# A change to a kernel

A Trainium2 kernel in raw Bass. Each change is traced through the code before it is run; then its result is given, and at the end why.

## The inputs

From the reference program:

~~~python
D_MODEL = 1024
BATCH = 1
SEQ = 512
DEPTH = 2
GRID_W = 64
CTX_LEN = 256
QBLK = 128
ROPE_THETA = 10000.0
EPS = 1e-6
POOL_GROUPS = 4
POOL_CH = 64
POOL_DIM = POOL_GROUPS * POOL_CH
POOL_WINDOWS = (2, 4, 8, 16)
HEAD_DIM = 64
GQA_HEADS = 12
GQA_KV_HEADS = 4
GQA_GROUP = GQA_HEADS // GQA_KV_HEADS
GQA_Q_DIM = GQA_HEADS * HEAD_DIM
GQA_KV_DIM = GQA_KV_HEADS * HEAD_DIM
L0_IN = POOL_DIM + GQA_Q_DIM + 2 * GQA_KV_DIM
L0_MIX = POOL_DIM + GQA_Q_DIM
MLA_HEADS = 8
MLA_NOPE = 64
MLA_ROPE = 32
MLA_QK = MLA_NOPE + MLA_ROPE
MLA_V = 64
MLA_Q_LORA = 384
MLA_KV_LORA = 256
NA_HEADS = 8
NA_HEAD_DIM = 64
NA_DIM = NA_HEADS * NA_HEAD_DIM
NA_ROWS = 8
NA_COLS = 16
L1_IN = MLA_Q_LORA + MLA_KV_LORA + MLA_ROPE + 3 * NA_DIM
L1_MIX = MLA_HEADS * MLA_V + NA_DIM
FFN_DIM = -(-8 * D_MODEL // (3 * 256)) * 256
DEPTH_2 = 1
N_HEADS = D_MODEL // HEAD_DIM
N_MOBA = N_HEADS // 4
N_FOX = (N_HEADS - N_MOBA) // 2
N_DIL = N_HEADS - N_MOBA - N_FOX
N_ALIBI = N_MOBA + N_DIL
def setup_inputs(seed=0):
    out = dict(first_inputs(seed))
    for name, value in second_inputs(seed + 1).items():
        if name != "x":
            out[name + "_2"] = value
    return out
def setup_inputs(seed=0):
    import zlib
    import numpy as np
    out = dict(_drawn_inputs(seed))
    spreads = {}
    factors = {'l0_norm_mix': 3.039,
     'l0_pool_scale': 3.076,
     'l0_q_gain': 8.0,
     'l0_k_gain': 8.0,
     'l1_norm_mix': 6.691,
     'l1_mla_q_a_gain': 8.0,
     'l1_mla_kv_a_gain': 4.081,
     'l1_mla_q_gain': 8.0,
     'l1_mla_k_gain': 8.0,
     'l1_na_q_gain': 8.0,
     'l1_na_k_gain': 8.0,
     'l1_na_rpb': 8.0,
     'attn_norm_2': 2.983,
     'q_gain_2': 6.324,
     'k_gain_2': 6.273,
     'out_gain_2': 37.494,
     'mlp_norm_2': 10.606}
    for name, (base, spread) in spreads.items():
        noise = np.random.default_rng([zlib.crc32(name.encode()), seed]).standard_normal(out[name].shape)
        drawn = base * np.exp(spread * noise) if base else spread * noise
        out[name] = jnp.asarray(drawn.astype(out[name].dtype))
    for name, factor in factors.items():
        out[name] = (out[name] * factor).astype(out[name].dtype)
    return out
~~~

## The kernel

This version passes the check below. Parts that the changes do not touch are left out, as marked.

~~~python
from contextlib import ExitStack
import numpy as np
import concourse.bass as bass
from concourse import mybir
ALU = mybir.AluOpType
ACT = mybir.ActivationFunctionType
F32 = mybir.dt.float32
F32R = mybir.dt.float32r
AX_X = mybir.AxisListType.X
P = 128
D = 1024
KD = D // P
# ... lines 13 to 32 left out
def shape_tables():
    p = np.arange(P)
    same64 = (p[:, None] // HD == p[None, :] // HD)
    mats = np.zeros((P, 7, P), np.float32)
# ... lines 37 to 62 left out
    for g, w in enumerate(POOL_W):
        for lo_t, n in ((0, TX), (TX, TC)):
            t = np.arange(n)
            cnt = np.clip(t - w // 2 + w, 0, n) - np.clip(t - w // 2, 0, n)
# ... lines 67 to 90 left out
def build(nc, A, out):
    with ExitStack() as ctx:
        def sb(name, shape, dt=F32):
            return ctx.enter_context(nc.sbuf_tensor(name, shape, dt))
        def sem(name):
            return ctx.enter_context(nc.semaphore(name))
# ... lines 97 to 111 left out
        mats = sb("mats", [P, 6, P])
# ... lines 113 to 117 left out
        cs = sb("cs", [P, KD, 32])
# ... lines 119 to 127 left out
        G = [ctx.enter_context(nc.psum_tensor(f"G{i}", [P, 1024], F32)) for i in range(4)]
# ... lines 129 to 133 left out
        af, bf = plain_a[:], plain_b[:]
        def part(base, at, *dims):
            n = int(np.prod(dims))
            v = base[:, at:at + n]
            if len(dims) == 1:
                return v
            return v.rearrange("p (a b) -> p a b", a=dims[0])
        ident, ones_d, blk64, ones_q, ones_kv, rot64 = (mats[:, i, :] for i in range(6))
        halves = vrow[:, 0, :]
        q0T, k0T = part(bf, 0, 6, T), part(bf, 6 * T, 2, T)
        PB = 8 * T
        UPW = 8 + TX + 8 + 8 + TC + 8
        upad, ptmp = part(bf, PB, 2, UPW), part(bf, PB + 2 * UPW, 2, UPW)
        dT = part(bf, PB + 4 * UPW, 2, T)
        nrm0, rsm0 = part(bf, PB + 2 * T, T), part(bf, PB + 3 * T, 6, P)
        v0 = part(vreg, 0, 6, GKV * HD)
        nqT, nkT = part(bf, 0, 4, TX), part(bf, 4 * TX, 4, T)
        nv = part(bf, 5120, 6, NAH * HD)
        ckvn, cqn = part(bf, 8192, 2, T), part(bf, 9728, 3, TX)
        mqT, mkT = part(af, 0, MH, TX), part(af, MH * TX, MH, T)
        o1 = part(af, 10240, 4, TX)
        mvx, mvc = part(bf, 10240, 4, 512), part(vreg, 0, 2, 512)
        tab_a, tab_b = part(af, 4096, 4, 768), part(af, 0, 4, 512)
        namask, rpb_rows = ssq[:], arow[:].rearrange("p a b -> p (a b)").rearrange("p (a b) -> p a b", a=4)
        ot12, nrm2 = rope, vreg[:, 1024:1024 + TX]
        craw = part(vreg, 0, 3, TX)
        krbuf = ssq
        invb, invt = ssq[:, 0:TX], stat[:, 2, 0:16]
        krr, krsq = part(ssq, 0, 6, MROPE), part(ssq, 192, 6, MROPE)
        krt = [part(ssq, 384 + 128 * i, 4, MROPE) for i in range(2)]
        krb, krs = ssq[:, 640:646], ssq[:, 648:654]
        tcos, tsin = (part(rope[:, 0, :], 128 * i, 4, MROPE) for i in range(2))
        rgain = [rope[:, 0, 256 + MROPE * i:256 + MROPE * i + MROPE] for i in range(2)]
        cosg = [part(rope[:, 1, :], 256 * i, 4, MROPE) for i in range(2)]
        sing = [part(rope[:, 1, :], 256 * i + 128, 4, MROPE) for i in range(2)]
        wkv1 = rt[:].rearrange("p a b -> p (a b)")
        kvraw = part(bf, 5120, 2, T)
        q2T, k2T, v2 = part(bf, 0, 8, TX), part(bf, 4096, 8, TX), part(bf, 8192, 4, D)
        ot3 = part(af, 0, 2, TX)
        foxtab = af[:, 1024:1024 + 7680].rearrange("p (a b c) -> p a b c", a=3, b=2)
        slopetab = [rt, part(af, 8704, 2, TX)]
        band0, sel = part(af, 9728, TX), part(af, 10240, N_FOX, P)
        diag3, ssg3 = part(af, 11008, TX), part(af, 11520, TX)
# ... lines 177 to 182 left out
        nrm3 = part(bf, 4096, KD, TX)
        fhi = big_b[:, 0:4096].rearrange("p (k t) -> p k t", k=KD)
        flo = big_b[:, 4096:8192].rearrange("p (k t) -> p k t", k=KD)
        gsig = part(vreg, 0, 3, TX)
# ... lines 187 to 193 stand in the diff
            def __init__(self, tiles):
                self.tiles = tiles
            def __getitem__(self, at):
                return self.tiles[at[1]][:, at[2]]
# ... lines 198 to 224 left out
        plan = {}
        cnt = {"r": 0, "u": 0, "g": 0, "a": 0}
# ... lines 227 to 229 left out
        def use_ring(n_dmas=1):
            r = cnt["r"]
            cnt["r"] += 1
            before = ring_total[r - RING] if r >= RING else 0
            ring_total.append(before + 16 * n_dmas)
            return r
        def plan_unit(key, split=True, n_dmas=1, r=None):
# ... lines 237 to 239 left out
            if split:
                u = cnt["u"]
                cnt["u"] += 1
                unit_ring.append(r)
            plan[key] = (u, r, cnt["g"])
            cnt["g"] += 1
        def plan_aux(key, group=None):
            if group is None:
                group = cnt["g"]
                cnt["g"] += 1
            plan[key] = (cnt["a"], group)
            cnt["a"] += 1
            return group
        def plan_ada(l, i):
            for q in range(4):
                plan_unit(("ada", l, i, q), split=False)
                if q:
                    cnt["g"] -= 1
                    plan["ada", l, i, q] = plan["ada", l, i, q][:2] + (cnt["g"] - 1,)
# ... lines 259 to 262 left out
        for i in (1, 2):
            for q in range(4):
                plan["ada", 0, i, q] = (None, None, cnt["g"])
            cnt["g"] += 1
# ... lines 267 to 277 left out
        def plan_inputs(st, units, vts, sums, two=(), ada=(), deferred=None):
            seq = []
            open_group = None
            early = None
            for n in range(len(units) + 2):
                if n < len(units):
                    plan_unit((st, "U", n), True, 2 if n in two else 1, early)
                    early = None
                    seq.append(("U", n))
                if n == 1 and deferred is not None:
                    plan_aux(("spread", deferred), plan_aux(("norm", deferred)))
# ... lines 289 to 295 stand in the diff
                if n - 1 in vts:
                    plan_aux((st, "V", n - 1))
                    seq.append(("V", n - 1))
                if n - 1 in sums:
                    open_group = plan_aux((st, "S", n - 1), None if sums[n - 1]["start"] else open_group)
                    seq.append(("S", n - 1))
                if n - 2 in sums and sums[n - 2]["rope"]:
                    plan_aux((st, "R", n - 2))
                    seq.append(("R", n - 2))
            plan[st, "seq"] = seq
# ... lines 306 to 327 left out
        LAST_GAIN = (0, 3)
        ADA_IN0 = [LAST_GAIN, None] + [(0, 4 + i) for i in range(8)]
        ADA_WOUT0 = [(1, i) for i in range(7)]
        ADA_DOWN0 = [None] + [(1, 7 + i) for i in range(5)]
        plan_inputs("in0", L0_COLS, L0_V, S0, two=L0_Q, ada=ADA_IN0)
        plan_aux(("pool", 0))
        plan_aux(("pool", 1))
        def plan_square(key, ada=()):
            early = None
            n_dmas = 5 if key == ("wout", 0) else 1
            for m in range(KD):
                plan_unit(key + (m,), n_dmas=n_dmas, r=early)
                early = None
                if 0 < m <= len(ada) and ada[m - 1]:
                    plan_aux(("adaT",) + ada[m - 1])
                if m < len(ada) and ada[m]:
                    early = use_ring(n_dmas)
                    plan_ada(*ada[m])
# ... lines 346 to 460 left out
        class Pairs:
            def __init__(self, st, units, per, lag, banks, wide, spread):
# ... lines 463 to 469 left out
                for un in units:
# ... lines 471 to 474 left out
                    for g in range(len(groups)):
                        if g % 3 == 1:
                            n_dve += 1
                            self.by.append(("ptd", n_dve))
                        else:
                            n_act += 1
                            self.by.append(("pta", n_act))
                    self.act.append(n_act)
                    self.dve.append(n_dve)
                self.base.append(len(self.by))
# ... lines 485 to 489 left out
            def bank(self, key):
                b = self.use[key] % 2
                return G[3][:, 512 * b:512 * b + 512]
            def scores(self, n, h):
                b = 512 * (n % 2) if self.banks == 2 else 0
                return G[h][:, b:b + self.units[n]["w"]]
# ... lines 496 to 549 left out
            if 3 <= n < PA3.n + 3:
                PA3.take(("pv", n - 3))
        PH = {}
        def stage_sems(st, *names):
            for n in names:
# ... lines 555 to 561 stand in the diff
        stage_sems("norm5", "inv")
        stage_sems("latent", "hi", "lo")
        stage_sems("lat", "wkv", "cos", "gain", "table", "krsq", "step", "square", "ss", "std", "tok", "vcopy")
        stage_sems("att2", "rpb0", "rpb1", "mask", "table")
        stage_sems("fin", "x", "copy", "out")
# ... lines 567 to 587 left out
        stage_sems("att3", "slope", "foxtab", "cumrow", "foxrow", "rowfree", "square", "added", "gsum", "gcopy", "gstd",
# ... lines 589 to 593 left out
        def when(what, count):
            return PH[what], count + BASE.get(what, 0)
        def product_of(key, j=0):
            u, r, _ = plan[key]
            if r is None:
                return PH["set", "staged"], key[2]
# ... lines 600 to 609 left out
            eng.sem_inc(gfree[group_of(key) % 4], 1)
        def ps(key, n=T, rows=P):
            return G[group_of(key) % 4][0:rows, 0:n]
        block = ctx.enter_context(nc.Block())
        @block.sync
# ... lines 615 to 621 stand in the diff
                r = plan["ada", l, i, q][1]
                if r >= RING:
                    sp.wait_ge(raw_free[r % RING], r // RING)
                sp.dma_start(raw[:, r % RING].rearrange("p (a b) c -> p a (b c)", a=2),
                             w[:, 2 * q:2 * q + 2, 512 * i:512 * i + 512]).then_inc(landed[r % RING], 16)
            with nc.allow_non_contiguous_dma(reason="small vectors"):
                def rows_of(name, width=P):
                    return A[name].rearrange("(a p) -> a p", p=width)
                two = lambda name, w: A[name].rearrange("a (b p) -> (a b) p", p=w)
                sp.dma_start(ident, A["mats"][:, 0]).then_inc(PH["set", "cond"], 16)
                sp.wait_ge(*when(("set", "zero"), 1))
                for key, src in (("c", two("c", P)), ("c_ctx", rows_of("c_ctx"))):
                    sp.dma_start(vrow[VC[key]:VC[key] + KD, 1, :], src).then_inc(PH["set", "cond"], 16)
                for q in range(RING):
                    load_ada(0, 0, q)
                sp.dma_start(ones_d, A["mats"][:, 1]).then_inc(PH["set", "ones"], 16)
                for q in range(4):
                    load_staged(1, q)
                at = 0
                for name in ("l0_ada_b", "l0_norm_mix", "l0_norm_ffn", "l1_ada_b", "l1_norm_mix", "l1_norm_ffn"):
                    n = A[name].shape[0] // P
                    sp.dma_start(vrow[at:at + n, 0, :], rows_of(name)).then_inc(PH["set", "rows"], 16)
                    at += n
                for key, src in (("an2", two("attn_norm_2", P)),
# ... lines 646 to 648 left out
                                 ("q2", A["q_gain_2"].rearrange("a (b c) d -> (a b) (c d)", c=2)),
                                 ("k2", A["k_gain_2"].rearrange("a (b c) d -> (a b) (c d)", c=2))):
                    n = src.shape[0]
                    sp.dma_start(vrow[VC[key]:VC[key] + n, 1, :], src).then_inc(PH["set", "rows"], 16)
                for key, name in (("q0", "l0_q_gain"), ("k0", "l0_k_gain"), ("nq", "l1_na_q_gain"), ("nk", "l1_na_k_gain")):
                    for i in range(2):
                        sp.dma_start(vrow[VC[key]:VC[key] + 1, 1, HD * i:HD * i + HD],
                                     A[name].rearrange("(a p) -> a p", a=1)).then_inc(PH["set", "rows"], 16)
                for key, name in (("mq", "l1_mla_q_gain"), ("mk", "l1_mla_k_gain")):
                    sp.dma_start(vrow[VC[key]:VC[key] + 1, 1, 0:HD],
# ... lines 659 to 665 stand in the diff
                if r >= RING:
                    sp.wait_ge(raw_free[r % RING], r // RING + j)
                at = 0
                for src, width in blocks:
                    ins = sp.dma_start(raw[:, r % RING, 0:rows, at:at + width], src)
                    ins.then_inc(landed[r % RING], 16)
                    at += width
            def ada(l, i):
                for q in range(4):
                    load_ada(l, i, q)
# ... lines 676 to 684 stand in the diff
                def tile(m):
                    if key == ("wout", 0):
                        paired_rows(m)
                        return
                    load(plan[key + (m,)][1], [(w[:, :, P * m:P * m + P], P)], rows=rows)
                for m in range(KD):
                    if not (0 < m <= len(ada_groups) and ada_groups[m - 1]):
                        tile(m)
                    if m < len(ada_groups) and ada_groups[m]:
                        tile(m + 1)
                        ada(*ada_groups[m])
            def paired_rows(m):
                r = plan["wout", 0, m][1]
                cols = slice(P * m, P * m + P)
                heads = A["l0_w_out"][POOL_ROWS:, :].rearrange("(g h j p) n -> h p g j n", g=2, h=2, j=3)
                if r >= RING:
                    sp.wait_ge(raw_free[r % RING], r // RING)
                sp.dma_start(raw[:, r % RING, 0:2, :], columns("l0_w_out")[:, 0:2, cols]).then_inc(landed[r % RING], 16)
                for h in range(2):
                    for g in range(2):
                        sp.dma_start(raw[HD * h:HD * h + HD, r % RING, 2 + 3 * g:5 + 3 * g, :],
                                     heads[h][:, g, :, cols]).then_inc(landed[r % RING], 16)
            def relative_rows(t):
                with nc.allow_non_contiguous_dma(reason="small table"):
                    for head in (2 * t, 2 * t + 1):
                        for r in range(TX // GRID):
                            src = bass.AP(pad_dram.tensor, (head * 15 + 7 - r) * 47, [[1, 16], [47, 8], [1, 32]])
                            sp.dma_start(rpb_rows[16 * r:16 * r + 16, head % 4].rearrange("p (a b) -> p a b", a=8),
                                         src).then_inc(PH["att2", f"rpb{t % 2}"], 16)
            def square_matrix(name, l):
                w = columns(name) if len(A[name].shape) == 2 else A[name].rearrange("a (k p) n -> p (a k) n", p=P)
                r0 = plan["wout", l, 0][1]
                with sp.Fori(0, 2) as j:
                    for b in range(4):
                        load(r0 + b, [(w[:, :, bass.ds((j * 4 + b) * P, P)], P)], j)
            def ffn(l, ups, down, chunks):
                for c, (f0, nf) in enumerate(chunks):
                    r0 = plan["up", l, c, 0][1]
                    per = 4 // len(ups)
                    with sp.Fori(0, nf // per) as j:
# ... lines 725 to 731 left out
                    with sp.Fori(0, 2) as j:
# ... lines 733 to 738 left out
            sp.wait_ge(*when(("in0", "rotated"), 8))
            sp.dma_start(wkv1, wkv[:, 1, :]).then_inc(PH["lat", "wkv"], 16)
            inputs("in1", "l1_w_in", L1_COLS)
            for i, (w, width) in enumerate(((wq[:, 0], 768), (wq[:, 1], 768), (wq[:, 2], 768), (wkv[:, 0], 1024))):
                r = LATW[i]
                sp.wait_ge(raw_free[r % RING], r // RING)
                sp.dma_start(raw[:, r % RING].rearrange("p a b -> p (a b)")[:, 0:width],
# ... lines 746 to 748 left out
            for t in (2, 3):
                sp.wait_ge(*when(("att2", "table"), 2 * (t - 1)))
# ... lines 751 to 755 left out
            up2 = A["w_up_2"].rearrange("a (k p) n -> p (a k) n", p=P)
            down2 = A["w_down_2"].rearrange("a (k p) n -> p (a k) n", p=P)
            ffn(2, [up2], down2, FF2_CHUNKS)
            for t in range(4):
                sp.wait_ge(*when(("fin", "copy"), t + 1))
                sp.dma_start(out[0, P * t:P * t + P, :], ostage[:, t, :]).then_inc(PH["fin", "out"], 16)
            sp.wait_ge(*when(("fin", "out"), 64))
        @block.gpsimd
        def _(pool):
            pool.memset(vrow[:, 1, :], 0.0).then_inc(PH["set", "zero"], 1)
            pool.memset(cs[:], 0.0).then_inc(PH["set", "cszero"], 1)
# ... lines 767 to 769 left out
            with nc.allow_non_contiguous_dma(reason="small table"):
                pool.dma_start(zrow[0:NAH * 15, :], A["l1_na_rpb"].rearrange("h r c -> (h r) c")).then_inc(PH["set", "padrow"], 16)
            pool.wait_ge(*when(("set", "padrow"), 16))
            pool.tensor_copy(zpad[0:NAH * 15, 8:39], zrow[0:NAH * 15, ::-1]).then_inc(PH["set", "pad"], 1)
# ... lines 774 to 939 left out
        def _(act):
# ... lines 941 to 954 left out
            def ada(l, i):
                act.wait_ge(*product_of(("ada", l, i, 3)))
                turn = i + 12 * l
                if turn >= 2:
                    act.wait_ge(*auxiliary(("adaT", (turn - 2) // 12, (turn - 2) % 12)))
                key = ("ada", l, i, 3)
                release(act.activation(arow[:, turn % 2, :], G[group_of(key) % 4][:, 0:512], ACT.Copy), key)
# ... lines 962 to 1191 left out
            def ffn(l, chunks, ranges, last_i):
# ... lines 1193 to 1195 left out
                for c, (f0, nf) in enumerate(chunks):
# ... lines 1197 to 1200 left out
                    def gated_turn(j):
                        for b in range(4):
# ... lines 1203 to 1205 left out
                            if b % 2 == 0:
# ... lines 1207 to 1209 left out
                                act.activation(qr[:, b // 2, 0:n], G[g][:, 0:n], ACT.Silu).then_inc(PH[sems, "act"], 1)
# ... lines 1211 to 1246 left out
                    for m in range(KD):
# ... lines 1248 to 1251 left out
                        if l == 0 and last and m < len(ADA_DOWN0) and ADA_DOWN0[m]:
                            ada(*ADA_DOWN0[m])
# ... lines 1254 to 1258 left out
            act.dma_start(xtok[:, 0:4, :], A["x"].rearrange("a (t p) d -> p (a t) d", p=P)).then_inc(PH["set", "xload"], 16)
            act.dma_start(xtok[:, 4:6, :], A["ctx"].rearrange("a (t p) d -> p (a t) d", p=P)).then_inc(PH["set", "cload"], 16)
            act.wait_ge(*auxiliary("cond"))
            act.wait_ge(*when(("set", "cszero"), 1))
            act.activation(cs[:, :, 0], ps("cond")[:, 0:KD], ACT.Silu)
            act.activation(cs[:, :, 1], ps("cond")[:, KD:2 * KD], ACT.Silu).then_inc(PH["set", "silu"], 1)
# ... lines 1265 to 1270 left out
            for t in range(6):
                if t == 4:
                    act.wait_ge(*when(("set", "cload"), 16))
                ins = act.activation(bf[:, D * t:D * t + D], xtok[:, t, :], ACT.Square, accum_out=stat[:, 2, t:t + 1])
# ... lines 1275 to 1278 left out
            ada(0, 0)
            ada(0, 1)
# ... lines 1281 to 1285 left out
                act.sem_inc(PH["set", "xact"], 1)
            act.wait_ge(*auxiliary("vec"))
            act.dma_start(halves[0:12], A["mats"][0:12, 6]).then_inc(PH["set", "halves"], 16)
            ada(0, 2)
# ... lines 1290 to 1300 left out
            ada(*LAST_GAIN)
# ... lines 1302 to 1304 left out
            with nc.allow_non_contiguous_dma(reason="small vectors"):
                act.dma_start(rope[:], A["rope"][:, 0:2]).then_inc(PH["set", "tables"], 16)
                act.dma_start(dT, A["icnt"]).then_inc(PH["set", "icnt"], 16)
                act.dma_start(bfox[:], A["b_forget_2"].rearrange("a b -> b a")).then_inc(PH["set", "b"], 16)
                act.wait_ge(*when(("set", "poolz"), 1))
                for g in range(4):
                    o = HD * (g % 2)
                    act.dma_start(poolw[o:o + HD, g // 2, o:o + HD], A["l0_pool_w"][g]).then_inc(PH["set", "poolw"], 16)
# ... lines 1313 to 1318 stand in the diff
                return f
            inputs("in0", S0, L0_V, 12, {n: pool_tile(i) for i, n in enumerate(L0_POOL)}, ada_groups=ADA_IN0)
            for i in range(2):
                key = ("pool", i)
# ... lines 1323 to 1329 left out
            act.dma_start(rope[:, 0, 0:256], A["tokrope"]).then_inc(PH["lat", "cos"], 16)
            for i, name in enumerate(("l1_mla_q_gain", "l1_mla_k_gain")):
                act.dma_start(rgain[i], bass.AP(A[name].tensor, HD, [[0, P], [1, MROPE]])).then_inc(PH["lat", "gain"], 16)
# ... lines 1333 to 1341 left out
            act.dma_start(namask, A["namask"].rearrange("p a b -> p (a b)")).then_inc(PH["att2", "mask"], 16)
# ... lines 1343 to 1347 left out
            act.dma_start(band12[:], A["band"][:, 1:3, 0:TX]).then_inc(PH["set", "band"], 16)
# ... lines 1349 to 1367 left out
            act.dma_start(band0, A["band"][:, 0, 0:TX]).then_inc(PH["set", "tri"], 16)
            act.dma_start(sel[0:N_FOX], A["sel"]).then_inc(PH["set", "tri"], 16)
            act.dma_start(tri, A["band"][:, 3, 3 * P:4 * P]).then_inc(PH["set", "tri"], 16)
# ... lines 1371 to 1374 left out
        def _(pe):
            def take_group(g):
                if g >= 4:
                    pe.wait_ge(gfree[g % 4], g // 4)
            def unit(key, rhi, rlo, ranges, k_tiles=KD, j=0, h_ready=None, between={}):
# ... lines 1380 to 1383 left out
                for k in range(k_tiles):
                    if h_ready is not None:
                        pe.wait_ge(*when(h_ready[:2], k + 1 + (h_ready[2] if len(h_ready) > 2 else 0)))
                    for t0, w in ranges:
                        o = G[g % 4][:, t0:t0 + w]
# ... lines 1389 to 1395 left out
            def first_units(keys, ranges_of, h_ready, rhs=(hhi, hlo), order=range(KD), after=0, between={}):
                for key in keys:
                    _, r, g = plan[key]
                    pe.wait_ge(raw_free[r % RING], r // RING + 1)
                    take_group(g)
                steps = [(at, i) for at in range(KD - 2) for i in range(len(keys))]
                steps += [(at, i) for i in range(len(keys)) for at in range(KD - 2, KD)]
                for at, i in steps:
# ... lines 1404 to 1406 left out
                    for t0, w in ranges_of(i):
                        o = G[g % 4][:, t0:t0 + w]
# ... lines 1409 to 1415 left out
            def ada(l, i):
                g = plan["ada", l, i, 0][2]
                take_group(g)
                for q in range(4):
                    r = plan["ada", l, i, q][1]
                    pe.wait_ge(landed[r % RING], ring_total[r])
                    w = raw[:, r % RING].rearrange("p (a b) c -> p a (b c)", a=2)
                    for k in range(2):
                        cg = 2 * (q % 2) + k
# ... lines 1425 to 1430 stand in the diff
                key = ("ada", l, i, 3)
                pe.wait_ge(gfree[group_of(key) % 4], group_of(key) // 4 + 1)
                pe.wait_ge(*when(("set", "adasel"), 1))
                take_group(g)
                for b in range(4):
                    mm = pe.matmul(G[g % 4][:, 2 * b:2 * b + 2], arow[:, turn % 2, P * b:P * b + P], adasel[:],
                                   start=True, stop=True)
                aux(mm)
            def latent_rows():
# ... lines 1440 to 1443 left out
                for n in range(LAT + 2):
                    if n < LAT:
                        a, g = plan["lat", "rows", n]
                        take_group(g)
# ... lines 1448 to 1451 left out
                        for k, w in enumerate(weights):
                            for t0 in range(0, width, 512):
                                t1 = min(t0 + 512, width)
                                mm = pe.matmul(G[g % 4][:, t0:t1], x[:, k], w[:, t0:t1], start=k == 0,
                                               stop=k == len(weights) - 1)
                        aux(mm)
                    if n >= 2:
                        a, g = plan["lat", "turn", n - 2]
                        take_group(g)
                        pe.wait_ge(*when(("lat", "tok"), n - 1))
                        for h in range(MH):
                            mm = pe.transpose(G[g % 4][0:MQK, P * h:P * h + P], tokens_of(n - 2)[:, h], ident)
                        aux(mm)
            def latent_key_rows():
                a, g = plan["lat", "kr"]
                take_group(g)
                pe.wait_ge(*when(("in1", "kr"), 1))
                for t in range(6):
                    mm = pe.transpose(G[g % 4][:, MROPE * t:MROPE * t + MROPE], krbuf[HD:MQK, P * t:P * t + P],
# ... lines 1471 to 1474 left out
            def norm(i, n):
                a, g = plan["norm", i]
                pe.wait_ge(*when((f"res{i}", "ssq"), KD))
                take_group(g)
                for t in range(n // P):
                    mm = pe.matmul(G[g % 4][:, t:t + 1], ssq[:, P * t:P * t + P], ones_d[:, 0:1], start=True, stop=True)
                aux(mm)
                a, g = plan["spread", i]
                take_group(g)
                pe.wait_ge(*when((f"norm{i}", "diag"), 1))
                for t0 in range(0, n, 512):
                    w = min(512, n - t0)
                    mm = pe.matmul(G[g % 4][:, t0:t0 + w], ones_d, rsb[:, 0, t0:t0 + w], start=True, stop=True)
                aux(mm)
            def mean_squares(i):
                a, g = plan["norm", i]
                pe.wait_ge(*when((f"res{i}", "ssq"), KD))
                take_group(g)
                for t in range(4):
                    mm = pe.matmul(G[g % 4][:, t:t + 1], ssq[:, P * t:P * t + P], ones_d[:, 0:1], start=True, stop=True)
                aux(mm)
            def spread_roots(i):
                a, g = plan["spread", i]
                pe.wait_ge(*when((f"norm{i}", "diag"), 1))
                aux(pe.matmul(G[g % 4][:, 0:TX], ones_d, rsb[:, 0, 0:TX], start=True, stop=True))
            def late_norm(i):
                return {2: lambda: mean_squares(i), KD - 1: lambda: spread_roots(i)}
            def inputs(st, sums, vts, rhs, n_units, ranges_of, h_ready=None, deferred=None):
                vs = sorted(vts)
                for op, n in plan[st, "seq"]:
                    if op in ("A", "AT"):
                        if n != LAST_GAIN:
                            (ada if op == "A" else ada_turn)(*n)
                        continue
                    if op == "U":
                        if deferred is not None and n < 2:
# ... lines 1511 to 1518 stand in the diff
                    a, g = plan[st, op, n]
                    if op == "V":
                        i = vs.index(n)
                        pe.wait_ge(*when((st, "vcopy"), i + 1))
                        take_group(g)
                        tiles = 4 if st == "in2" else 6
                        for t in range(tiles):
                            mm = pe.transpose(G[g % 4][:, P * t:P * t + P], tmp[:, i % 2, P * t:P * t + P], ident)
                    elif op == "S":
                        it = sums[n]
                        pe.wait_ge(*when((st, "square"), it["s"] + 1))
                        if it["start"]:
                            take_group(g)
                        for t0 in range(0, it["n"], 512):
                            w = min(512, it["n"] - t0)
                            mm = pe.matmul(G[g % 4][:, t0:t0 + w], it["mat"], sq[:, it["s"] % 2, t0:t0 + w],
                                           start=it["start"], stop=it["stop"])
                    else:
                        it = sums[n]
                        pe.wait_ge(*when((st, "normed"), normed_before(sums, it["s"] + 1)))
                        take_group(g)
                        mm = pe.matmul(G[g % 4][:, 0:TX], rot64, it["dst"][:, 0:TX], start=True, stop=True)
# ... lines 1541 to 1561 left out
            def pair_turn(C, n, g):
# ... lines 1563 to 1569 left out
                for i, (h, j) in enumerate(C.groups[n][g]):
                    at = 512 * (u % 2) + P * i
                    mm = pe.transpose(G[2][:, at:at + P], C.probs(n, h)[:, P * j:P * j + P], ident)
# ... lines 1573 to 1659 left out
            def square(key, rhs, ranges, k_tiles=KD, ada_groups=(), first_ready=None):
                for m in range(KD):
                    unit(key + (m,), rhs[0], rhs[1], ranges, k_tiles=k_tiles, h_ready=first_ready if m == 0 else None)
                    if 0 < m <= len(ada_groups) and ada_groups[m - 1]:
                        ada_turn(*ada_groups[m - 1])
                    if m < len(ada_groups) and ada_groups[m]:
                        ada(*ada_groups[m])
            def wout(l, rhs, ranges):
                square(("wout", l), rhs, ranges, ada_groups=ADA_WOUT0 if l == 0 else ())
            def ffn(l, chunks, ranges, h_ready):
                per = 4 if l == 2 else 2
                tiles = 0
                for c, (f0, nf) in enumerate(chunks):
# ... lines 1673 to 1678 left out
                    elif c == 0:
# ... lines 1680 to 1696 left out
            aux(pe.transpose(G[g % 4][:, 0:2 * KD], vrow[0:2 * KD, 1, :], ident[0:2 * KD, 0:2 * KD]))
            pe.wait_ge(*when(("set", "silu"), 1))
            def turn_tokens(m):
                a, g = plan["xin", m]
                take_group(g)
# ... lines 1702 to 1717 stand in the diff
            for m in range(4):
                turn_tokens(m)
            ada_staged(1)
            for m in range(4, KD):
# ... lines 1722 to 1725 left out
            take_group(g)
            for t0, w in X_CTX:
                mm = pe.matmul(G[g % 4][:, t0:t0 + w], ones_d, rsb[:, 0, t0:t0 + w], start=True, stop=True)
# ... lines 1729 to 1731 left out
            take_group(g)
            pe.transpose(G[g % 4][:, 0:P], vrow[:, 0, :], ident)
            aux(pe.transpose(G[g % 4][:, P:P + VROWS2], vrow[0:VROWS2, 1, :], ident[0:VROWS2, 0:VROWS2]))
            ada_turn(0, 0)
            ada_staged(2)
            ada_turn(0, 1)
            ada_turn(0, 2)
# ... lines 1739 to 1741 left out
            for i in range(2):
                a, g = plan["pool", i]
                take_group(g)
                for t0, w in X_CTX:
                    mm = pe.matmul(G[g % 4][:, t0:t0 + w], poolw[:, i, :], dT[:, i, t0:t0 + w], start=True, stop=True)
# ... lines 1747 to 1789 left out
            for t in range(4):
                a, g = plan["xout", t]
                take_group(g)
# ... lines 1793 to 1796 left out
        def _(dve):
            dve_step = PH["set", "steps"]
            chain = [0]
            def mark(ins):
                chain[0] += 1
                return ins.then_inc(dve_step, 1)
# ... lines 1803 to 1941 left out
            def pair_copies(C, n):
                if 0 <= n < C.n and len(C.groups[n]) > 1:
# ... lines 1944 to 1948 left out
                    dve.tensor_copy(C.turned(n)[:, 512:512 + w],
                                    G[2][:, 512 * (u % 2):512 * (u % 2) + w]).then_inc(PH[C.st, "ptd"], 1)
# ... lines 1951 to 2146 left out
            def residual_tiles(keys, i, ranges, gate, ada_groups=()):
                n = sum(r[1] for r in ranges)
                for m in range(KD + 1):
                    if m < KD:
# ... lines 2151 to 2155 left out
                        if 0 < m <= len(ada_groups) and ada_groups[m - 1]:
                            ada_columns(*ada_groups[m - 1])
# ... lines 2158 to 2170 left out
            def ffn(l, chunks, ranges, gate, last_i):
# ... lines 2172 to 2174 left out
                for c, (f0, nf) in enumerate(chunks):
# ... lines 2176 to 2181 left out
                    def gated_turn(j):
                        for b in range(2):
# ... lines 2184 to 2189 left out
                            dve.tensor_tensor(sq[:, b, 0:n], G[gu][:, 0:n], qr[:, b, 0:n], ALU.mult).then_inc(PH[sems, "prod"], 1)
# ... lines 2191 to 2197 left out
                    def plain_turn(j):
                        for b in range(4):
# ... lines 2200 to 2202 left out
                            dve.scalar_tensor_tensor(out=qr[:, b % 2, 0:n], in0=G[g][:, 0:n], scalar=0.0, in1=invb,
# ... lines 2204 to 2225 left out
            mark(dve.memset(eps[:], EPS))
            dve.wait_ge(*when(("set", "cond"), 48))
            dve.tensor_reduce(adasel[:], ident.rearrange("p (a b) -> p b a", b=32)[:, 0:2, :], AX_X,
                              ALU.add).then_inc(PH["set", "adasel"], 1)
            dve.wait_ge(*when(("set", "cond"), 48))
# ... lines 2231 to 2237 stand in the diff
                dve.tensor_copy(xT[:, m, :], ps(key)).then_inc(PH["res0", "x"], 1)
                dve.wait_ge(*when(("res0", "x"), m + 1))
                free(dve, key)
            dve.wait_ge(*when(("norm0", "std"), 1))
# ... lines 2242 to 2252 left out
                dve.tensor_tensor(xn[:, m, :], xT[:, m, :], ps(key), ALU.mult).then_inc(PH["set", "xnorm"], 1)
# ... lines 2254 to 2257 left out
            dve.tensor_copy(vcol[:, 1, 0:VROWS2], ps("vec")[:, P:P + VROWS2]).then_inc(PH["set", "cols"], 1)
            dve.wait_ge(*when(("set", "cols"), 1))
# ... lines 2260 to 2279 left out
                    dve.wait_ge(*when(("norm0", "hi"), k + 1))
                    dve.tensor_tensor(hlo[:, k, :], tmp[:, k % 2, :], hhi[:, k, :].bitcast(F32),
                                      ALU.subtract).then_inc(PH["norm0", "h"], 1)
            first_gain(2)
# ... lines 2284 to 2289 stand in the diff
            for c0, w, d in scaled:
                ins = mark(dve.tensor_scalar(vcol[:, 1, c0:c0 + w], vcol[:, 1, c0:c0 + w], float(d) ** -0.5, None, ALU.mult))
            dve.wait_ge(dve_step, chain[0])
            dve.sem_inc(PH["set", "cols"], 1)
# ... lines 2294 to 2340 left out
            def scaled_unit(n):
# ... lines 2342 to 2345 left out
                elif n == 24:
# ... lines 2347 to 2361 left out
            for t in range(4):
                dve.wait_ge(*auxiliary(("xout", t)))
                dve.tensor_copy(ostage[:, t, :], G[group_of(("xout", t)) % 4][:]).then_inc(PH["fin", "copy"], 1)
# ... lines 2365 to 2390 left out
~~~

## The check

Each version is built for the chip and then run in the instruction-level simulator with its race detector on. The run must end, and the outputs must be finite and agree with the reference within bounds. A version can fail by a data race, a semaphore race, a deadlock, NaN or inf, wrong values, a read of memory that it has not written, or a refusal by the build. The simulator fills memory that was never written with NaN and refuses most reads of bytes that still belong to an earlier tile. The race detector takes semaphore waits and drains, with what follows from them, as order. Queue order serves between TensorE's matmuls and transposes, except in the row-tile case below; on another engine it does not order a compute instruction's write after an earlier compute instruction's read, whatever the distance. It also counts as data races, when nothing orders them, two engines on one PSUM bank and 32-partition quadrant, reads included; two matmuls from different row tiles of one tiling mode into one bank and quadrant; and two Pool instructions in which different Q7 cores both read or both write the same 16 partitions, the cores being counted from each operand's start partition. A wait on an engine's compute instruction covers its earlier compute instructions. Most reads of SBUF or PSUM bytes last written under another tensor's name are refused, padding included.

## Change 1, to the kernel above

~~~diff
--- before.py
+++ after.py
@@ -187,7 +187,10 @@
         cum = rope[:, 0, :]
         lsig = rope[:, 1, :]
         xtok, xn = part(af, 0, 6, D), part(bf, 0, KD, T)
-        staged = {1: part(af, 6144, KD, 512), 2: part(bf, 8192, KD, 512)}
+        def staged(i, q):
+            if i == 3:
+                return part(bf if q < 2 else af, (6144 if q < 2 else 10240) + 1024 * (q % 2), 2, 512)
+            return part(af, 6144 + 1024 * q, 2, 512) if i == 1 else part(bf, 8192 + 1024 * q, 2, 512)
         ostage = part(af, 0, 4, D)
         zpad, zrow = part(bf, 0, 47), part(bf, 128, 31)
         class Tiles:
@@ -289,7 +292,12 @@
                 if 0 < n <= len(ada) and ada[n - 1]:
                     plan_aux(("adaT",) + ada[n - 1])
                     seq.append(("AT", ada[n - 1]))
-                if n < len(ada) and ada[n]:
+                if n < len(ada) and ada[n] == LAST_GAIN:
+                    for q in range(4):
+                        plan[("ada",) + LAST_GAIN + (q,)] = (None, None, cnt["g"])
+                    cnt["g"] += 1
+                    seq.append(("A", LAST_GAIN))
+                elif n < len(ada) and ada[n]:
                     early = use_ring(2 if n + 1 in two else 1)
                     plan_ada(*ada[n])
                     seq.append(("A", ada[n]))
@@ -555,7 +563,7 @@
                 PH[st, n] = sem(f"{st}_{n}")
         stage_sems("set", "xact", "gain", "rest", "xnorm", "cload", "ones", "staged", "cond", "tables", "zero", "rows", "cols", "xload", "padrow", "pad", "poolw", "poolz",
                    "silu", "b", "icnt", "band", "steps", "mats", "cszero", "adasel", "halves", "tri")
-        stage_sems("staged", *[f"{i}{q}" for i in (1, 2) for q in range(4)])
+        stage_sems("staged", *[f"{i}{q}" for i in (1, 2, 3) for q in range(4)])
         stage_sems("in0", "pooling", "pooled", "pooly", "pooldone")
         stage_sems("in1", "kr")
         stage_sems("in2", "fg", "cum", "evac", "gate")
@@ -615,7 +623,7 @@
         def _(sp):
             def load_staged(i, q):
                 w = A["l0_ada_w"].rearrange("(k p) n -> p k n", p=P)
-                sp.dma_start(staged[i][:, 2 * q:2 * q + 2, :],
+                sp.dma_start(staged(i, q),
                              w[:, 2 * q:2 * q + 2, 512 * i:512 * i + 512]).then_inc(PH["staged", f"{i}{q}"], 16)
             def load_ada(l, i, q):
                 w = A[f"l{l}_ada_w"].rearrange("(k p) n -> p k n", p=P)
@@ -659,7 +667,6 @@
                                  A[name].rearrange("(a p) -> a p", a=1)[:, 0:HD]).then_inc(PH["set", "rows"], 16)
                 for q in range(4):
                     load_staged(2, q)
-                sp.dma_start(mats[:, 2:6], A["mats"][:, 2:6]).then_inc(PH["set", "mats"], 16)
             def columns(name):
                 return A[name].rearrange("(k p) n -> p k n", p=P)
             def load(r, blocks, j=0, rows=KD):
@@ -676,9 +683,13 @@
             def inputs(st, name, cols, ada_groups=()):
                 w = columns(name) if len(A[name].shape) == 2 else A[name].rearrange("a (k p) n -> p (a k) n", p=P)
                 for n in range(len(cols)):
-                    if n == 0 or n > len(ada_groups) or not ada_groups[n - 1]:
+                    if n == 0 or n > len(ada_groups) or ada_groups[n - 1] in (None, LAST_GAIN):
                         load(plan[st, "U", n][1], [(w[:, :, c:c + m], m) for c, m in cols[n]])
-                    if n < len(ada_groups) and ada_groups[n]:
+                    if st == "in0" and n == 1:
+                        for q in range(4):
+                            load_staged(3, q)
+                        sp.dma_start(mats[:, 2:6], A["mats"][:, 2:6]).then_inc(PH["set", "mats"], 16)
+                    if n < len(ada_groups) and ada_groups[n] not in (None, LAST_GAIN):
                         load(plan[st, "U", n + 1][1], [(w[:, :, c:c + m], m) for c, m in cols[n + 1]])
                         ada(*ada_groups[n])
             def square_with_ada(key, w, rows, ada_groups):
@@ -1313,6 +1324,7 @@
             def pool_tile(i):
                 def f(key):
                     g = ps(key)
+                    act.wait_ge(*when(("set", "cols"), 2))
                     act.activation(upad[:, i, 8:8 + TX], g[:, 0:TX], ACT.Copy)
                     ins = act.activation(upad[:, i, 24 + TX:24 + T], g[:, TX:T], ACT.Copy)
                     release(ins, key)
@@ -1425,6 +1437,16 @@
                         mm = pe.matmul(G[g % 4][32 * cg:32 * cg + 32, 0:512], cs[:, 2 * q + k, :], w[:, k],
                                        start=q < 2, stop=q >= 2)
                     mm.then_inc(raw_free[r % RING], 1)
+            def ada_staged(i):
+                g = plan["ada", 0, i, 0][2]
+                take_group(g)
+                for q in range(4):
+                    pe.wait_ge(PH["staged", f"{i}{q}"], 16)
+                    for k in range(2):
+                        cg = 2 * (q % 2) + k
+                        mm = pe.matmul(G[g % 4][32 * cg:32 * cg + 32, 0:512], cs[:, 2 * q + k, :], staged(i, q)[:, k],
+                                       start=q < 2, stop=q >= 2)
+                mm.then_inc(PH["set", "staged"], 1)
             def ada_turn(l, i):
                 a, g = plan["adaT", l, i]
                 turn = i + 12 * l
@@ -1511,8 +1533,10 @@
                             unit((st, "U", n), rhs[0], rhs[1], ranges_of(n), h_ready=h_ready if n == 0 else None,
                                  between=late_norm(deferred) if n else {})
                         elif n == 0:
-                            late = {1: lambda: ada(*LAST_GAIN), 2: lambda: ada_turn(*LAST_GAIN)} if st == "in0" else {}
+                            late = {1: lambda: ada_staged(3), 2: lambda: ada_turn(*LAST_GAIN)} if st == "in0" else {}
                             first_units([(st, "U", 0), (st, "U", 1)], ranges_of, h_ready, between=late)
+                            if st == "in0":
+                                pe.wait_ge(*when(("set", "mats"), 16))
                         elif n > 1:
                             unit((st, "U", n), rhs[0], rhs[1], ranges_of(n))
                         continue
@@ -1702,16 +1726,6 @@
                 for t in range(6):
                     mm = pe.transpose(G[g % 4][:, P * t:P * t + P], xtok[:, t, P * m:P * m + P], ident)
                 aux(mm)
-            def ada_staged(i):
-                g = plan["ada", 0, i, 0][2]
-                take_group(g)
-                for q in range(4):
-                    pe.wait_ge(PH["staged", f"{i}{q}"], 16)
-                    for k in range(2):
-                        cg = 2 * (q % 2) + k
-                        mm = pe.matmul(G[g % 4][32 * cg:32 * cg + 32, 0:512], cs[:, 2 * q + k, :], staged[i][:, 2 * q + k],
-                                       start=q < 2, stop=q >= 2)
-                mm.then_inc(PH["set", "staged"], 1)
             ada(0, 0)
             pe.wait_ge(*when(("set", "xload"), 16))
             pe.wait_ge(*when(("set", "cload"), 16))
@@ -2231,7 +2245,6 @@
             mark(dve.tensor_reduce(qmask[:], ident[0:12, 0:12].rearrange("p (a b) -> p a b", b=2), AX_X, ALU.add))
             mark(dve.memset(zero8[:], 0.0))
             mark(dve.memset(stat[:], 0.0))
-            mark(dve.memset(upad[:], 0.0))
             for m in range(4):
                 key = ("xin", m)
                 dve.wait_ge(*auxiliary(key))
@@ -2284,6 +2297,8 @@
             first_norm(0)
             first_gain(3)
             first_norm(4)
+            dve.wait_ge(PH["set", "staged"], 3)
+            mark(dve.memset(upad[:], 0.0))
             mark(dve.memset(vcol[HD:MQK, 1, VC["mq"]:VC["mk"] + 1], 1.0))
             dve.wait_ge(dve_step, chain[0])
             scaled = ((VC["q2"], 8, HD), (VC["q0"], 1, HD), (VC["nq"], 1, HD), (VC["mq"], 1, MQK))
~~~

### Trace

1. The diff, in order.
 - `staged` becomes a function. Units 1 and 2 keep their places. Unit 3 takes bf 6144..8191 (q 0, 1) and af 10240..12287 (q 2, 3).
 - `plan_inputs`: LAST_GAIN = (0, 3) gets a PSUM group but no ring slots.
 - Four new semaphores, `staged_30` to `staged_33`.
 - `load_staged` uses the function. The DMA of `mats[:, 2:6]` moves from setup into SP's `inputs`, after U1.
 - SP's `inputs` treats LAST_GAIN like None, and loads staged 3 at n == 1 of in0.
 - ACT's `pool_tile` waits cols >= 2.
 - PE's `ada_staged` moves up, serves LAST_GAIN in `first_units`, and a mats wait follows.
 - DVE's `upad` memset moves from the start to after `first_norm(4)`, behind staged >= 3.

2. Old addresses. `part(af, 6144, KD, 512)[:, 2q:2q+2]` starts at 6144 + 1024q, and the new call gives the same. For unit 2, 8192 + 1024q is also unchanged. Each view is [128, 2, 512], which matches the source slice, and PE reads `staged(i, q)[:, k]`, k = 0, 1, as [128, 512]. Unit 3 ends at bf 8192 and af 12288. `o1` already ends at af 12288 and `v2` at bf 12288, so both are inside the tensors.

3. Does staged 3 land on live bytes? With T = 768, `xn` is bf 0..6143 and ACT's square scratch `bf[:, D*t:D*t+D]` ends at 6144. `zpad` and `zrow` lie below 160. Staged 2 starts at 8192, and `dT` is 9344..10879. In af, `xtok` ends at 6144 and staged 1 at 10240. The one early printed writer of bf 6144..7743 was the `upad` memset, and it is gone from there. Both halves are free when SP issues the loads.

4. Could `hhi`/`hlo` share plain_a's bytes? Their definition is left out. If they did fill 12288 columns of that memory, tiles 0..3 of either half would end at 3072 or 9216, below 10240. Tiles 4..7 are made in `first_norm(4)`, after `first_gain(3)`, which consumes the columns of LAST_GAIN and so follows the staged reads. Even that layout closes, as far as the printed order reaches.

5. Group plan by hand. n = 0: U0 takes group g, LAST_GAIN g+1. n = 1: U1 takes g+2, adaT g+3. The old `plan_ada` also netted one group, because q = 1, 2, 3 decrement `cnt["g"]`. So the four groups still occupy four different G tensors, and the ada matmuls cannot clear bits in the banks of U0 or U1.

6. Ring plan. Four uses disappear. SP's Fori loops advance `r // RING + j` once per four loads, and `for q in range(RING): load_ada(0, 0, q)` covers the four quarters, so RING is 4. A shift by 4 keeps r % 4 everywhere, and `ring_total` is computed from the uses. U1 no longer comes early; it takes the next slot at n = 1. SP trips: n = 0 loads U0; n = 1 loads U1 since ada[0] is LAST_GAIN; n = 2 loads U2 since ada[1] is None, then U3 and ada (0, 4); n = 3 skips. The plan gives U2, U3, then ada at n = 2. The orders agree.

7. Staged count. `ada_staged(1)`, `(2)`, `(3)` each add one in PE order. ACT's `ada(0, 3)` reaches `return PH["set", "staged"], key[2]`, because r is None, and key[2] is 3. The count fits. `release` then frees group g+1. PE's `ada` is skipped for LAST_GAIN by `if n != LAST_GAIN`, so nothing reads a ring number of None.

8. The moved matmuls. q = 0 starts column tiles 0 and 1, q = 1 starts 2 and 3, q = 2 and 3 accumulate on them. That puts one group in each 32-partition quadrant, and the Trainium skill's PSUM page clears written-bits by bank and quadrant, so no start disturbs another tile. Each q waits its own semaphore for 16, the full DMA increment.

9. Can PE and SP block each other? SP reaches staged 3 after U0 and U1, whose slots 0 and 1 were freed by `ada(0, 0)`'s matmuls. The staged 3 loads have no wait. PE starts `ada_staged(3)` inside `first_units`, where the old `ada(*LAST_GAIN)` stood. No new cycle forms in the printed lines.

10. DVE's new wait. It stands after `first_norm(4)`. That call already depends on `first_gain(3)`, so PE has finished `ada_staged(3)`; staged >= 3 is met. It orders PE's reads of bf 6144..7743 before the memset, and PE had waited for the DMA writes.

11. Could ACT write `upad` before the memset zeroes it? `dve.sem_inc(PH["set", "cols"], 1)` follows `dve.wait_ge(dve_step, chain[0])`, whose chain includes the memset's mark, and the printed earlier increment is 1. So cols >= 2 implies zeroed padding. DVE needs nothing printed between the memset and that increment that waits on ACT's pool tiles. Pooling that waits on ACT's tiles inherits the order, so padding is read as zeros. The remainder of staged 3, bf 7744..8191, belongs later to `ptmp` and `nrm0`, both fed by products behind PE's `first_units`.

12. Removing an early mark shifts `set_steps`. The printed marks were eps 1, qmask 2, zero8 3, stat 4, upad 5. DVE's own waits use `chain[0]` and adjust. A wait on another engine for a literal 5 would now be met much later and might block. ACT writes `stat[:, 2, t]` and needs the stat memset, for which 4 suffices; the lines ahead of that loop (1265 to 1270) are left out. This remains unresolved by sight, but a wait naming stat needs 4, which did not move.

13. mats. `blk64`, `ones_q`, `ones_kv` and `rot64` are slices 2 to 5, and the printed reads of them are PE matmuls for sums and rotation. The new `pe.wait_ge(*when(("set", "mats"), 16))` comes after U0 and U1 and before any S or R of in0. If an older wait remains after `ada(0, 0)` in an omitted line, SP can still reach the DMA. `ident` and `ones_d` have their own loads.

14. Semaphores: four more against the 256 on the core, of which some are reserved. The total cannot be formed since several declarations are left out. Names and scope close: LAST_GAIN is assigned before `plan_inputs("in0", ...)`, and `ada_staged` precedes its call.

15. Weighing. No fault is met in the printed lines. What remains is possible only in omitted lines: a literal steps count and the semaphore total. The riskiest new access is staged 3 under `upad`'s bytes, closed by `dve.wait_ge(PH["set", "staged"], 3)` and by ACT's cols >= 2. The forecast is that the version passes.

Verdict before the run: it passes the check (chance of passing: 79 in 100).

### Result

The version passed the check. It also gave the right result on a Trainium2 chip.

## Why change 1 passed

A near version failed with a data race:

~~~text
RaceCondition: Single-core race (core 0)
READ(mats) without proper synchronization with prior op WRITE(mats) that updates set_mats to 16, but this READ only waited on set_mats >= 0. The prior op is SDMA packets on HWDGE queue of SP (qSPDynamicHW) engines 0,1,2,3,4,5,6,7,8,9,10,11,12,13,14,15 (#46 on engine 0).
Prior Instruction I-103 :  SP DMACopy out=[dt.float32@mats_set+256:[[768, 128], [1, 512]]] in=[dt.float32@const_mats_dram_set+256:[[896, 128], [1, 512]]] queue=qSPDynamicHW mode=Copy oob_is_err=True cce_op=AluOpType.bypass single_packet=False ant_dge_precooked=True  update:S[set_mats]+=16
[cut]
~~~

From that version to this one:

~~~diff
--- before.py
+++ after.py
@@ -1325,4 +1325,5 @@
                 def f(key):
                     g = ps(key)
+                    act.wait_ge(*when(("set", "cols"), 2))
                     act.activation(upad[:, i, 8:8 + TX], g[:, 0:TX], ACT.Copy)
                     ins = act.activation(upad[:, i, 24 + TX:24 + T], g[:, TX:T], ACT.Copy)
@@ -1535,4 +1536,6 @@
                             late = {1: lambda: ada_staged(3), 2: lambda: ada_turn(*LAST_GAIN)} if st == "in0" else {}
                             first_units([(st, "U", 0), (st, "U", 1)], ranges_of, h_ready, between=late)
+                            if st == "in0":
+                                pe.wait_ge(*when(("set", "mats"), 16))
                         elif n > 1:
                             unit((st, "U", n), rhs[0], rhs[1], ranges_of(n))
~~~

The easiest place to break is the load of `mats[:, 2:6]`, moved from setup to SP's `inputs`, behind U0, U1 and four staged loads. `blk64`, `ones_q`, `ones_kv` and `rot64` are those slices, and PE's "S" and "R" matmuls read them.

Before the change the load was issued ahead of U0. A likely protection was therefore the wait for a later SP load's full 16: the Trainium skill's DMA page says the semaphore write lands only after every earlier write from that SDMA engine. Any explicit mats wait in left-out lines cannot be seen. After the move, the landings of U0 and U1 say nothing about mats.

The near version shows this. Its message names the write at `mats_set+256`, 512 elements wide, exactly slices 2 to 5, and a READ that "only waited on set_mats >= 0". The reader is cut off; it is likely an early sum matmul on PE.

The added `pe.wait_ge(*when(("set", "mats"), 16))`, after `first_units`, precedes every later PE read and asks for the full increment. The deciding rule, from the message and the DMA page, is that a read needs an order after the load's full completion count, or after that of a later load on the same queue that used the same SDMA engines.

The other added line, `act.wait_ge(*when(("set", "cols"), 2))`, orders ACT's `upad` writes after the moved memset; no run without only that line is shown.

The trace in hindsight. The forecast was right. Step 13 decided it, quoting the mats wait and placing it before any sum or rotation of in0. It did not say what had ordered those reads before the move, and its "If an older wait remains" is a guess; the near version's message shows no mats wait before the racing read. Step 11 closed the `upad` order. Steps 4, 9, 12 and 14 rested partly on left-out lines: the place of `hhi`, waits hidden from print, a literal steps count, the semaphore total. The pass settles the doubts of 12 and 14 for this build. Recounted: UPW is 800, which the trace does not state, and it gives `upad` 6144 to 7743 and `dT` 9344 to 10879, both as stated.

To carry over. When a DMA is moved later on its queue, check each reader of its bytes for its own wait on that load's full count, since waits on loads once issued after it may have covered it and no longer do.
